# A change to a kernel

A Trainium2 kernel in raw Bass. Each change is traced through the code before it is run; then its result is given, and at the end why.

## The inputs

From the reference program:

~~~python
D_MODEL = 1024
BATCH = 1
SEQ = 512
DEPTH = 2
DEC_BATCH = 1
DEC_SEQ = 64
PAST_LEN = 512
CHUNK = 64
Q_BLOCK = 128
HEAD_DIM = 64
N_HEADS = (3 * D_MODEL // 4) // HEAD_DIM
MIX_WIDTH = N_HEADS * HEAD_DIM
MEM_WIDTH = D_MODEL // 4
N_MEM_HEADS = MEM_WIDTH // HEAD_DIM
N_MEM = 256
D_FF = -(-8 * D_MODEL // (3 * 256)) * 256
N_FOX = (DEPTH + 1) // 2
N_SB = DEPTH // 2
FOX_IN = 3 * MIX_WIDTH + N_HEADS + MEM_WIDTH
SB_IN = 3 * MIX_WIDTH + MEM_WIDTH
EPS = 1e-6
SCALE = HEAD_DIM ** -0.5
kernel_name = "fox_stickbreak_memory_streaming_step"
_drawn_inputs = setup_inputs
def setup_inputs(seed: int = 0) -> dict:
    key = jax.random.key(seed)
    ks = jax.random.split(key, 24)
    nrm = lambda k, shape, s=1.0: jax.random.normal(k, shape, jnp.float32) * s
    return {
        "x_prompt": nrm(ks[0], (BATCH, SEQ, D_MODEL)),
        "x_sample": nrm(ks[1], (DEC_BATCH, DEC_SEQ, D_MODEL)),
        "mem_prompt": nrm(ks[2], (BATCH, N_MEM, D_MODEL)),
        "cache_fox_k": nrm(ks[3], (N_FOX, DEC_BATCH, PAST_LEN, N_HEADS, HEAD_DIM)),
        "cache_fox_v": nrm(ks[4], (N_FOX, DEC_BATCH, PAST_LEN, N_HEADS, HEAD_DIM)),
        "cache_fox_logf": jax.nn.log_sigmoid(2.0 + nrm(ks[5], (N_FOX, DEC_BATCH, PAST_LEN, N_HEADS))),
        "cache_sb_k": nrm(ks[6], (N_SB, DEC_BATCH, PAST_LEN, N_HEADS, HEAD_DIM)),
        "cache_sb_v": nrm(ks[7], (N_SB, DEC_BATCH, PAST_LEN, N_HEADS, HEAD_DIM)),
        "cache_mem_k": nrm(ks[8], (DEPTH, DEC_BATCH, N_MEM, N_MEM_HEADS, HEAD_DIM)),
        "cache_mem_v": nrm(ks[9], (DEPTH, DEC_BATCH, N_MEM, N_MEM_HEADS, HEAD_DIM)),
        "g_mix": 1.0 + nrm(ks[10], (DEPTH, D_MODEL), 0.02),
        "w_in_fox": nrm(ks[11], (N_FOX, D_MODEL, FOX_IN), D_MODEL ** -0.5),
        "b_f": 2.0 + nrm(ks[12], (N_FOX, N_HEADS), 0.5),
        "w_in_sb": nrm(ks[13], (N_SB, D_MODEL, SB_IN), D_MODEL ** -0.5),
        "g_mem": 1.0 + nrm(ks[14], (DEPTH, D_MODEL), 0.02),
        "w_mem_kv": nrm(ks[15], (DEPTH, D_MODEL, 2 * MEM_WIDTH), D_MODEL ** -0.5),
        "w_out": nrm(ks[16], (DEPTH, MIX_WIDTH + MEM_WIDTH, D_MODEL), (MIX_WIDTH + MEM_WIDTH) ** -0.5),
        "g_ffn": 1.0 + nrm(ks[17], (DEPTH, D_MODEL), 0.02),
        "w_gate_up": nrm(ks[18], (DEPTH, D_MODEL, 2 * D_FF), D_MODEL ** -0.5),
        "w_down": nrm(ks[19], (DEPTH, D_FF, D_MODEL), D_FF ** -0.5),
        "g_final": 1.0 + nrm(ks[20], (D_MODEL,), 0.02),
    }
def setup_inputs(seed=0):
    import zlib
    import numpy as np
    out = dict(_drawn_inputs(seed))
    spreads = {}
    factors = {'g_mem': 2.76, 'g_ffn': 2.871, 'g_final': 8.632, 'cache_sb_k': 8.0, 'cache_sb_v': 3.172}
    for name, (base, spread) in spreads.items():
        noise = np.random.default_rng([zlib.crc32(name.encode()), seed]).standard_normal(out[name].shape)
        drawn = base * np.exp(spread * noise) if base else spread * noise
        out[name] = __import__('jax').numpy.asarray(drawn.astype(out[name].dtype))
    for name, factor in factors.items():
        out[name] = (out[name] * factor).astype(out[name].dtype)
    return out
~~~

## The kernel

This version passes the check below. Parts that the changes do not touch are left out, as marked.

~~~python
from contextlib import ExitStack
import concourse.bass as bass
import concourse.mybir as mybir
import numpy as np
from concourse.alu_op_type import AluOpType as ALU
F32 = mybir.dt.float32
F32R = mybir.dt.float32r
BF16 = mybir.dt.bfloat16
ACT = mybir.ActivationFunctionType
AX = mybir.AxisListType.X
P = 128
D_MODEL = 1024
SEQ = 512
DEC = 64
PAST = 512
DEPTH = 2
HD = 64
HEADS = 12
N_MEM = 256
# ... lines 20 to 22 left out
SCALE = HD ** -0.5
BIG = 1e30
TOK = DEC + SEQ
HALF = TOK // 2
KT = D_MODEL // P
FT = D_FF // P
PAIRS = HEADS // 2
MEM_PAIRS = MEM_HEADS // 2
QT = SEQ // P
MB = N_MEM // P
KEYS_S = PAST + DEC
SLAB = KT * P
IN_TILES = 2 + 3 * PAIRS
OUT_TILES = KT
GU_TILES = 2 * FT
CHUNKS = (6, 8, 8)
CHUNK0 = (0, 6, 14)
OUT_PAIRS = KT // 2
PRODUCTS = 7
# ... lines 42 to 49 left out
ATTNS = MEM_PAIRS + PAIRS
UNITS = 2 * QT + 1
C_ID, C_MEAN, C_FOX, C_FOXS, C_SBN, C_SBNS, C_END = 0, 128, 256, 384, 448, 576, 640
# ... lines 53 to 55 left out
def at_least(eng, sem, value):
    if not (isinstance(value, int) and value <= 0):
        eng.wait_ge(sem, value)
def build(nc, x_t, mem_t, w_mkv, w_in, w_f, w_out, w_gu, w_dn, gains, b_f, ck, cv, clf, cmk, cmv,
          consts, y_t, k_o, v_o, lf_o, mk_o, mv_o):
    ctx = ExitStack()
    region = ExitStack()
    def sb(name, shape, dt=F32, stack=ctx):
        return stack.enter_context(nc.sbuf_tensor(name, shape, dt))
# ... lines 65 to 70 left out
    cst = sb("cst", [P, C_END])
    gain = sb("gain", [P, 7 * KT])
    mk = sb("mk", [P, DEPTH, MEM_PAIRS, N_MEM])
    mv = sb("mv", [P, DEPTH, MEM_PAIRS, MB * P])
    rstd = sb("rstd", [P, TOK])
    sumsq = sb("sumsq", [P, TOK])
    work_a = sb("work_a", [P, 2, TOK])
# ... lines 78 to 92 stand in the diff
    vs = at("vs", [P, 2, QT, P])
    vc, v = ([t[:, i] for i in range(2)] for t in (vcs, vs))
# ... lines 95 to 111 stand in the diff
    o_lo = sb("o_lo", [P, KT, TOK], F32R, inner)
    inner.close()
    m_raw = sb("m_raw", [P, KT, N_MEM], F32, region)
# ... lines 115 to 119 left out
    f_lo = sb("f_lo", [P, PRODUCTS, QT, HALF], F32R)
    f_new = sb("f_new", [P, 8, HALF])
    d_raw = sb("d_raw", [P, 4, QCOLS])
# ... lines 123 to 135 stand in the diff
    turned = psum("turned", [P, 512])
    out_ps = psum("out_ps", [P, 512])
    sem = lambda name: ctx.enter_context(nc.semaphore(name))
# ... lines 139 to 141 left out
    masks_made = sem("masks_made")
# ... lines 143 to 150 left out
    score_ready = sem("score_ready")
    score_free = sem("score_free")
    exp_in = sem("exp_in")
# ... lines 154 to 156 left out
    turned_ready = sem("turned_ready")
    turned_free = sem("turned_free")
    out_ready = sem("out_ready")
    out_hi = sem("out_hi")
    out_free = sem("out_free")
    qkv_ready = sem("qkv_ready")
    cache_in = [sem(f"cache_in{i}") for i in range(2)]
    cum_in = [sem(f"cum_in{i}") for i in range(2)]
# ... lines 165 to 180 left out
    zeroed = sem("zeroed")
    gate_in = sem("gate_in")
    gate_soft = sem("gate_soft")
    cum_made = sem("cum_made")
# ... lines 185 to 206 left out
    ident = cst[:, C_ID:C_ID + P]
    mean = cst[:, C_MEAN:C_MEAN + P]
    def raw(s, par, cols=SLAB):
# ... lines 210 to 221 left out
    MEM_ROUNDS = 2 * QT + 1
    PAIR_ROUNDS = 1 + 2 * QT + 2
    LAYER_ROUNDS = MEM_PAIRS * MEM_ROUNDS + PAIRS * PAIR_ROUNDS
    class Call:
        def __init__(self, layer, half, par, mem=False, tiles=(), spread=(0,) * UNITS, fill=0):
            self.layer, self.par, self.mem = layer, par, mem
            self.a = a = half * 2 + par
            self.last = isinstance(a, int) and a == ATTNS - 1
            self.stick = layer == 1 and not mem
            self.pair = None if mem else a - MEM_PAIRS
# ... lines 232 to 241 stand in the diff
            self.cums = half * 64
            self.tiles = tiles
            self.slabs = [fill * 6 + (layer_slab(layer) + t) for t, _ in tiles]
# ... lines 245 to 250 left out
        def sample_out(self):
            return score[:, 0, 0:P] if self.last else out_ps[:, 0:P]
        def buf(self, u):
            return (self.par + u) % 2
        def used(self, u):
            return self.use + (u + 1)
        def parts(self, u):
            w = self.width(u)
            if w > 512:
                return [(score[:, self.buf(u), 0:PAST], slice(0, PAST)), (out_ps[:, 0:DEC], slice(PAST, w))]
            return [(score[:, self.buf(u), 0:w], slice(0, w))]
# ... lines 262 to 274 stand in the diff
        last = Call(layer, ATTNS // 2 - 1, 1, False, [(IN_TILES, "o"), (IN_TILES + 1, "o")],
                    (0, 1, 2, 1, 1, 0, 0, 1, 1) + (1,) * 7)
        call(mem0, None, mem1)
        call(mem1, mem0, pair0)
        call(pair0, mem1, pair(1, 1, 8))
        with eng.Fori(0, (PAIRS - 2) // 2) as i:
            odd, even = pair(i + 1, 1, 8, i), pair(i + 2, 0, 11, i)
            call(odd, pair(i + 1, 0, 5, i), even)
            call(even, odd, pair(i + 2, 1, 14, i))
        call(last, pair(ATTNS // 2 - 1, 0, 5), None)
    def f_tile(j):
        chunk = max(c for c in range(len(CHUNKS)) if CHUNK0[c] <= j)
# ... lines 287 to 290 left out
    TAIL = ((5, 4), (3, 2), (6, 5), (4, 3), (7, 6))
# ... lines 292 to 304 left out
    def _(sp):
        def slab(s, par, src, cols=SLAB):
            if isinstance(s, int) and s in SPARE:
                sp.dma_start(raw(s, par), src).then_inc(spare_in[s - 2], 16)
                return
            at_least(sp, wlo_made, s - 7 if isinstance(s, int) and s < 10 else s - 1)
# ... lines 311 to 325 stand in the diff
                for hd in range(2):
                    row = cum_dram[bass.ds(c.pair * 2 + hd, 1), :]
                    sp.dma_start(ckb[par][:, hd, :], row[:, KEYS_S:].to_broadcast([P, SEQ])) \
# ... lines 329 to 334 stand in the diff
            tiles = slice(n * KT // 2, (n + 1) * KT // 2)
            sp.dma_start(m_raw[:, tiles, :], mem_t[:, tiles, :]).then_inc(mem_in[n], 16)
        slab(1, 1, w_mkv[0, 1])
        sp.dma_start(cst[:, :], consts).then_inc(const_in, 16)
        for s in range(2, 4):
            slab(s, s % 2, w_mkv[0, s])
        sp.dma_start(x[:, :, :], x_t).then_inc(x_in, 16)
        for s in range(4, MKV_SLABS):
            slab(s, s % 2, w_mkv[1, s % MKV_TILES])
        sp.dma_start(wf_raw[:, :], w_f).then_inc(wf_in, 16)
        sp.dma_start(bias_f[:, :], b_f).then_inc(wf_in, 16)
        sp.dma_start(lf[:, 0:PAST], clf).then_inc(clf_in, 16)
        for layer in range(DEPTH):
# ... lines 348 to 351 left out
            if layer:
                sp.wait_ge(d_done, LAYER_PRODUCTS * layer)
            else:
                sp.wait_ge(wlo_made, MKV_SLABS)
            cache(layer, 0, 0, True)
# ... lines 357 to 371 stand in the diff
                    slab(i * 2 + (s0 + IN_TILES + j), j,
                         w_out[layer, bass.ds(i * 2 + j, 1)].rearrange("a p c -> (a p) c"))
            def gate_up(t):
                slab(gu_slab(layer) + t, t % 2, w_gu[layer, 2 * f_tile(t // 2) + t % 2])
            def blocks(chunk, m):
# ... lines 377 to 379 left out
                if pair:
                    sp.wait_ge(dlo_made, (pair - 1) * PRODUCTS + 1)
                    sp.wait_ge(sums_made, (pair - 1) * 4 + 3)
# ... lines 383 to 423 left out
    def _(pool):
        def low(s, par, cols=SLAB):
            pool.wait_ge(whi_made, s + 1)
            pool.tensor_tensor(w_lo[par][:, 0:cols], raw(s, par, cols),
                               w_hi[par][:, 0:cols].bitcast(F32), ALU.subtract).then_inc(wlo_made, 1)
        def add_square(norm, m):
            if m:
                if m > 1:
                    pool.wait_ge(sq_added, norm * (KT - 1) + m - 1)
                pool.wait_ge(sq_made, norm * KT + m + 1)
                pool.tensor_tensor(sumsq[:, :], sumsq[:, :], work_c[:, m % 2, :], ALU.add) \
                    .then_inc(sq_added, 1)
# ... lines 436 to 442 stand in the diff
        for n in range(2):
            tiles = slice(n * KT // 2, (n + 1) * KT // 2)
# ... lines 445 to 456 left out
        for layer in range(DEPTH):
# ... lines 458 to 527 left out
    def _(pe):
# ... lines 529 to 540 left out
        def product(s, t, par, tpar, hi, lo, kts=KT, k0=0, first=True, last=True, before=None):
# ... lines 542 to 554 left out
        def turn_mem(s):
# ... lines 556 to 560 left out
            mm.then_inc(turned_ready, 1)
        for s in range(MKV_SLABS):
# ... lines 563 to 565 left out
            if s == 1:
                pe.wait_ge(const_in, 16)
                pe.wait_ge(m_sum_made, 1)
                for h in range(2):
                    pe.matmul(score[:, h, 0:P], mean, m_sum[:, h * P:(h + 1) * P],
# ... lines 571 to 600 stand in the diff
            for j in range(blocks):
                mm = pe.transpose(turned[:, j * P:(j + 1) * P], tile[:, j * P:(j + 1) * P], ident)
            if beside is not None:
                mm = pe.transpose(turned[:, blocks * P:(blocks + 1) * P], beside, ident)
            mm.then_inc(turned_ready, 1)
        def turn(c, u):
            pe.wait_ge(probs_ready, c.unit + (u + 1))
            turn_blocks(c.turned_round(u), work_b[:, c.buf(u), :], c.width(u) // P,
                        vf_z[:, 0:P] if u == 0 and not c.mem else None)
        def turn_rest(c):
# ... lines 611 to 632 stand in the diff
                               start=(j == 0), stop=(c.mem and j == count - 1))
            if not c.mem:
                mm = pe.matmul(c.sample_out(), vn[c.par][:, :], pts[:, QT * P:],
                               start=False, stop=True)
            mm.then_inc(out_ready, 1)
        def attention(c, prev, nxt):
            done = [0]
            def fill(pieces):
                for g in range(done[0], done[0] + pieces):
# ... lines 642 to 645 left out
                    if c.tiles[n][1] == "o":
                        row = (PAIRS, PAIRS + 1, 0, 1, 2, 3, 4)[k]
                        if row == 4:
                            pe.wait_ge(out_free, c.out)
                        passes(slot, row, o_hi[:, row, :], o_lo[:, row, :], slot, k == 0, False)
                    else:
                        mm = passes(slot, k, xg_hi[:, k, :], xg_lo[:, k, :], slot, k == 0, k == KT - 1)
                        if k == KT - 1:
                            mm.then_inc(slab_done, 1)
# ... lines 655 to 693 stand in the diff
                    if n == 0:
                        fill(2)
        for layer in range(DEPTH):
# ... lines 697 to 702 left out
            if layer == 0:
                pe.wait_ge(wf_lo_made, 1)
                pe.wait_ge(score_free, LAYER_USE[layer] + 2)
                for h in range(2):
                    for k in range(KT):
                        parts = ((wf_hi, xg_hi), (wf_hi, xg_lo), (wf_lo, xg_hi))
                        for n, (w, a) in enumerate(parts):
                            mm = pe.matmul(score[0:HEADS, h, 0:HALF], w[:, k * HEADS:(k + 1) * HEADS],
                                           a[:, k, h * HALF:(h + 1) * HALF],
# ... lines 712 to 726 stand in the diff
            with pe.Fori(1, OUT_TILES // 2) as i:
                for j in range(2):
# ... lines 729 to 735 left out
            def down(chunk, m):
                pair, kts = d_pair(layer, chunk, m), CHUNKS[chunk] // 2
                for r in range(PRODUCTS):
# ... lines 739 to 751 left out
                    for k in range(kts):
# ... lines 753 to 757 left out
                        for q, (w, a) in enumerate(((hi, f_hi), (hi, f_lo), (lo, f_hi))):
                            mm = pe.matmul(bank, w, a[:, f, k, :], start=(k == 0 and q == 0 and r in (0, 1, 3)),
                                           stop=(k == kts - 1 and q == 2), skip_group_check=True)
                    mm.then_inc(d_done, 1)
            for chunk, count in enumerate(CHUNKS):
                first, last = max(1, CHUNK0[chunk] // 2), (CHUNK0[chunk] + count) // 2
                with pe.Fori(first, last) as i:
                    for j in range(4):
# ... lines 766 to 772 stand in the diff
        pe.wait_ge(sq_made, KT * (2 * DEPTH + 1))
        pe.wait_ge(score_free, LAYER_USE[DEPTH])
        for h in range(2):
            cols = slice(h * HALF, (h + 1) * HALF)
            pe.matmul(score[:, h, 0:HALF], mean, sumsq[:, cols], start=True, stop=False)
            pe.matmul(score[:, h, 0:HALF], mean, work_c[:, (KT - 1) % 2, cols],
                      start=False, stop=True).then_inc(score_ready, 1)
    @block.scalar
    def _(act):
        def high(s, par, cols=SLAB):
# ... lines 783 to 788 left out
        def factor(use, width=TOK):
# ... lines 790 to 827 left out
        for s in range(MKV_SLABS):
# ... lines 829 to 839 left out
            if s == 6:
                act.wait_ge(wf_in, 32)
                act.activation(wf_hi[:, :], wf_raw[:, :], ACT.Copy).then_inc(wf_hi_made, 1)
            for m in X_BESIDE[s]:
# ... lines 844 to 850 stand in the diff
            act.wait_ge(score_ready, c.used(u))
            for z, cols in c.parts(u):
                act.activation(work_c[:, b, cols], z, ACT.Abs)
            act.drain()
            flat = work_c[:, b, 0:w]
            act.activation(flat, flat, ACT.Exp, scale=-1.0)
            act.drain()
            act.activation(flat, flat, ACT.Ln, bias=1.0).then_inc(soft_ready, 1)
        def exponential(c, u):
            b, w = c.buf(u), c.width(u)
            act.wait_ge(exp_in, c.unit + (u + 1))
# ... lines 862 to 880 stand in the diff
            if not c.mem:
                copy_round(c.turned_round(u) + 1, pts[:, QT * P:], turned[:, 0:P])
# ... lines 883 to 895 stand in the diff
                softplus(c, 0)
            for u in range(UNITS):
                if c.stick and u + 1 < UNITS:
                    softplus(c, u + 1)
                if u + 1 == UNITS and nxt is not None and nxt.stick:
                    softplus(nxt, 0)
# ... lines 902 to 916 stand in the diff
                        high(c.slabs[n] + 1, (c.tiles[n][0] + 1) % 2)
                if u == 1 and not c.mem:
# ... lines 919 to 921 left out
                        .then_inc(kv_stored, 16)
                    act.dma_start(v_o[c.layer, pair].rearrange("a p c -> (a p) c"), vf[:, :]) \
# ... lines 924 to 931 stand in the diff
            factor(LAYER_USE[layer])
            if layer == 0:
# ... lines 934 to 936 left out
                act.drain()
                act.activation(soft, soft, ACT.Exp, scale=-1.0)
                act.drain()
                act.activation(soft, soft, ACT.Ln, bias=1.0).then_inc(gate_soft, 1)
                act.wait_ge(cum_made, 1)
# ... lines 942 to 955 stand in the diff
                if m < OUT_TILES - 1:
                    high(s0 + IN_TILES + m + 2, m % 2)
# ... lines 958 to 1033 left out
    def _(dve):
# ... lines 1035 to 1076 left out
        def tile_out(slab, tpar, outs):
            dve.wait_ge(slab_done, slab + 1)
            for out, rows, scale in outs:
                src = acc[rows, tpar, :, 0:HALF]
                if scale is None:
                    last = dve.tensor_tensor(halves(out), src, halves(rstd[rows, :]), ALU.mult)
                else:
                    last = dve.scalar_tensor_tensor(out=halves(out), in0=src, scalar=scale,
                                                    in1=halves(rstd[rows, :]), op0=ALU.mult, op1=ALU.mult)
            return last
        def queries(slab, tpar, par, scale):
            dve.wait_ge(slab_done, slab + 1)
            for hd in range(2):
# ... lines 1090 to 1100 stand in the diff
                dve.wait_ge(soft_ready, c.pair * UNITS + (u + 1))
                tail = work_c[:, b, 0:w]
                for z, cols in c.parts(u):
                    dve.scalar_tensor_tensor(out=work_a[:, b, cols], in0=z, scalar=0.0, in1=work_c[:, b, cols],
                                             op0=ALU.max, op1=ALU.add)
                dve.drain()
                dve.tensor_tensor_scan(tail[:, ::-1], wide[:, ::-1], wide[:, ::-1], 0.0,
                                       ALU.add, ALU.bypass)
                dve.drain()
                for z, cols in c.parts(u):
                    last = dve.tensor_tensor(work_a[:, b, cols], z, work_c[:, b, cols], ALU.subtract)
                last.then_inc(exp_in, 1)
                dve.drain()
# ... lines 1114 to 1138 stand in the diff
            dve.reciprocal(inv[:, b:b + 1], total[:, b:b + 1])
            dve.drain()
            dve.tensor_scalar(work_b[:, b, 0:w], work_b[:, b, 0:w], inv[:, b:b + 1], None,
                              ALU.mult).then_inc(probs_ready, 1)
# ... lines 1143 to 1156 stand in the diff
            par = 0 if c.mem else 1 - c.par
            if what == "q":
                last = queries(slab, t % 2, par, -SCALE if c.layer == 0 else SCALE)
            elif what == "k":
                last = tile_out(slab, t % 2, [(kb[par][:, PAST:], slice(0, P), None)])
            else:
                if not c.mem:
                    dve.wait_ge(kv_stored, (c.a + (c.layer * PAIRS - 1)) * 32)
# ... lines 1165 to 1169 left out
            dve.sem_inc(acc_free, 1)
        def attention(c, prev, nxt):
            if prev is None:
                front(c, 0)
            for u in range(UNITS):
# ... lines 1175 to 1177 left out
                if u + 1 < UNITS:
                    front(c, u + 1)
                elif nxt is not None:
# ... lines 1181 to 1195 stand in the diff
            queries(s0, 0, 0, -SCALE).then_inc(qkv_ready, 1)
            dve.drain()
            dve.sem_inc(acc_free, 1)
            if layer == 0:
                y = work_a[0:HEADS, 0, :]
                dve.wait_ge(score_ready, LAYER_USE[layer] + 4)
                dve.tensor_tensor(halves(y), score[0:HEADS, :, 0:HALF], halves(rstd[0:HEADS, :]), ALU.mult)
                dve.drain()
                dve.sem_inc(score_free, 2)
                dve.wait_ge(wf_in, 32)
                dve.tensor_scalar(y, y, bias_f[:, 0:1], None, ALU.add).then_inc(gate_in, 1)
                dve.wait_ge(gate_soft, 1)
                dve.scalar_tensor_tensor(out=lf[:, PAST:], in0=y, scalar=0.0, in1=work_b[0:HEADS, 0, :],
                                         op0=ALU.min, op1=ALU.subtract)
# ... lines 1210 to 1225 stand in the diff
                dve.tensor_tensor(halves(x[:, m, :]), acc[:, m % 2, :, 0:HALF], halves(x[:, m, :]),
                                  ALU.add).then_inc(x_new, 1)
                dve.drain()
                dve.sem_inc(acc_free, 1)
# ... lines 1230 to 1331 left out
    rows, cols = w.shape
# ... lines 1333 to 1338 left out
    qs, ks = np.arange(P)[:, None] % DEC, np.arange(DEC)[None, :]
# ... lines 1340 to 1347 left out
def kernel(x_prompt, x_sample, mem_prompt, cache_fox_k, cache_fox_v, cache_fox_logf, cache_sb_k,
# ... lines 1349 to 1352 left out
    A = np.asarray
# ... lines 1354 to 1357 left out
    fox, stick = A(w_in_fox)[0], A(w_in_sb)[0]
# ... lines 1359 to 1387 left out
    outs = {
        "y_t": (P, KT, TOK),
        "k_o": (DEPTH, PAIRS, P, TOK),
        "v_o": (DEPTH, PAIRS, P, TOK),
        "lf_o": (HEADS, TOK),
        "mk_o": (DEPTH, MEM_PAIRS, P, N_MEM),
# ... lines 1394 to 1407 left out
    sample, prompt = slice(0, DEC), slice(DEC, TOK)
# ... lines 1409 to 1415 left out
~~~

## The check

Each version is built for the chip and then run in the instruction-level simulator with its race detector on. The run must end, and the outputs must be finite and agree with the reference within bounds. A version can fail by a data race, a semaphore race, a deadlock, NaN or inf, wrong values, a read of memory that it has not written, or a refusal by the build. The simulator fills memory that was never written with NaN and refuses most reads of bytes that still belong to an earlier tile. The race detector takes semaphore waits and drains, with what follows from them, as order. Queue order serves between TensorE's matmuls and transposes, except in the row-tile case below; on another engine it does not order a compute instruction's write after an earlier compute instruction's read, whatever the distance. It also counts as data races, when nothing orders them, two engines on one PSUM bank and 32-partition quadrant, reads included; two matmuls from different row tiles of one tiling mode into one bank and quadrant; and two Pool instructions in which different Q7 cores both read or both write the same 16 partitions, the cores being counted from each operand's start partition. A wait on an engine's compute instruction covers its earlier compute instructions. Most reads of SBUF or PSUM bytes last written under another tensor's name are refused, padding included.

## Change 1, to the kernel above

~~~diff
--- before.py
+++ after.py
@@ -78,15 +78,14 @@
     work_b = sb("work_b", [P, 2, TOK])
     work_c = sb("work_c", [P, 2, TOK])
     ident_b = sb("ident_b", [P, P], BF16)
-    mask_b = sb("mask_b", [P, P + DEC], BF16)
+    mask_b = sb("mask_b", [P, 2, P + DEC], BF16)
     eps = sb("eps", [P, 1])
     least = sb("least", [P, 2])
     total = sb("total", [P, 2])
     inv = sb("inv", [P, 2])
-    cq = sb("cq", [P, QT, HEADS])
-    cq_s = sb("cq_s", [P, PAIRS])
     at = lambda name, shape, dt=F32: sb(name, shape, dt, region)
-    qz = [at(f"qz{i}", [P, 2, TOK]) for i in range(2)]
+    qb = at("qb", [P, 2, TOK])
+    q = [qb[:, i, :] for i in range(2)]
     qs = [at(f"qs{i}", [P, 2 * DEC]) for i in range(2)]
     kb = [at(f"kb{i}", [P, PAST + TOK]) for i in range(2)]
     vcs = at("vcs", [P, 2, QT, P])
@@ -95,17 +94,17 @@
     vn = [at(f"vn{i}", [P, P]) for i in range(2)]
     vf_z = at("vf_z", [P, DEC + TOK])
     vf = vf_z[:, DEC:]
-    pt = at("pt", [P, QT, SEQ])
+    pt = [at(f"pt{i}", [P, QT, SEQ]) for i in range(2)]
     pts = at("pts", [P, QT * P + P])
     gates = at("gates", [P, 2, 2, SEQ])
     ckb = [gates[:, i] for i in range(2)]
-    ckbs = [at(f"ckbs{i}", [P, KEYS_S]) for i in range(2)]
-    cum = at("cum", [HEADS, PAST + TOK])
+    ckbs_cum = at("ckbs_cum", [P, 2 * KEYS_S])
+    ckbs = [ckbs_cum[:, i * KEYS_S:(i + 1) * KEYS_S] for i in range(2)]
+    cum = ckbs_cum[0:HEADS, 0:PAST + TOK]
     wf_raw = at("wf_raw", [P, KT * HEADS])
     wf_hi = at("wf_hi", [P, KT * HEADS], F32R)
     wf_lo = at("wf_lo", [P, KT * HEADS], F32R)
     bias_f = at("bias_f", [HEADS, 1])
-    dup = sb("dup", [HEADS, P], F32, region)
     lf = sb("lf", [HEADS, PAST + TOK], F32, region)
     inner = ExitStack()
     o_hi = sb("o_hi", [P, KT, TOK], F32R, inner)
@@ -123,13 +122,13 @@
     d_sum = sb("d_sum", [P, 2, QCOLS])
     d_hi = sb("d_hi", [P, RING, QCOLS], F32R)
     d_lo = sb("d_lo", [P, RING, QCOLS], F32R)
-    spare = [tile[:, 0:SLAB] for tile in (qz[0][:, :, :].rearrange("p h c -> p (h c)"),
-                                          qz[1][:, :, :].rearrange("p h c -> p (h c)"), kb[0], kb[1],
+    spare = [tile[:, 0:SLAB] for tile in (qb[:, :, :].rearrange("p i c -> p (i c)"),
+                                          pt[1][:, :, :].rearrange("p j c -> p (j c)"), kb[0], kb[1],
                                           vcs[:, :, :, :].rearrange("p i j c -> p (i j c)"),
                                           vs[:, :, :, :].rearrange("p i j c -> p (i j c)"))]
-    mvt = pt[:, :, 0:N_MEM]
+    mvt = pt[0][:, :, 0:N_MEM]
     m_sum = sumsq[:, 0:N_MEM]
-    m_sq = pt[:, :, :].rearrange("p j (a c) -> p (j a) c", a=2)
+    m_sq = pt[0][:, :, :].rearrange("p j (a c) -> p (j a) c", a=2)
     psum = lambda name, shape: ctx.enter_context(nc.psum_tensor(name, shape, F32))
     acc = psum("acc", [P, 2, 2, 512])
     score = psum("score", [P, 2, 512])
@@ -232,10 +231,10 @@
             self.o_tile = PAIRS + a if mem else a - MEM_PAIRS
             self.unit = (a + layer * ATTNS) * UNITS
             self.use = attn_use(layer, a)
-            start = 2 * DEPTH + 1 + layer * LAYER_ROUNDS
+            start = 2 * DEPTH + layer * LAYER_ROUNDS
             self.round = a * MEM_ROUNDS + start if mem else \
                 a * PAIR_ROUNDS + (start + MEM_PAIRS * (MEM_ROUNDS - PAIR_ROUNDS))
-            self.out = (a + layer * ATTNS) * 3
+            self.out = (a + layer * ATTNS) * 2
             self.qkv = layer * IN_TILES + a + 1 if mem else a * 3 + (layer * IN_TILES - 1)
             self.qk = self.qkv if mem else self.qkv - 1
             self.caches = (half + (layer * ATTNS // 2 + 1)) * 32
@@ -262,13 +261,13 @@
         def width(self, u):
             if u == 2 * QT:
                 return N_MEM if self.mem else KEYS_S
-            return N_MEM if self.mem else (u % QT + 1) * P
+            return N_MEM if self.mem else (u // 2 + 1) * P
         def turned_round(self, u):
             return self.round + (u if self.mem else u + 1)
     def calls(eng, layer, call):
         def pair(half, par, t, fill=0):
             return Call(layer, half, par, False, [(t + c, "qkv"[c]) for c in range(3)],
-                        (2, 2, 4, 3, 3, 2, 3, 3, 2), fill)
+                        (1, 3, 3, 3, 2, 3, 2, 3, 4), fill)
         mem0 = Call(layer, 0, 0, True, [(2, "k")], (1,) * 8 + (0,))
         mem1 = Call(layer, 0, 1, True, [(3, "q"), (4, "v")], (2,) * 7 + (1, 1))
         pair0 = pair(1, 0, 5)
@@ -311,15 +310,13 @@
             sp.dma_start(w_raw[:, par, 0:cols], src).then_inc(w_arrived[par], 16)
         def cache(layer, half, par, mem):
             c = Call(layer, half, par, mem)
-            at_least(sp, out_ready, 0 if layer == 0 and mem else c.out - 3)
+            at_least(sp, out_ready, 0 if layer == 0 and mem else c.out - (2 if mem else 3))
             if mem:
                 sp.dma_start(kb[par][:, 0:N_MEM], cmk[layer, par]).then_inc(cache_in[par], 16)
                 sp.dma_start(vc[par][:, 0:MB, :], cmv[layer, par].rearrange("p (j c) -> p j c", j=MB)) \
                     .then_inc(cache_in[par], 16)
                 return
             sp.dma_start(kb[par][:, 0:PAST], ck[layer, bass.ds(c.pair, 1)].rearrange("a p c -> (a p) c")) \
-                .then_inc(cache_in[par], 16)
-            sp.dma_start(vc[par][:, :, :], cv[layer, bass.ds(c.pair, 1)].rearrange("a p (j c) -> (a p) j c", j=QT)) \
                 .then_inc(cache_in[par], 16)
             if layer == 0:
                 sp.wait_ge(cum_out, 16)
@@ -329,6 +326,9 @@
                         .then_inc(cum_in[par], 16)
                     sp.dma_start(ckbs[par][hd * HD:(hd + 1) * HD, :],
                                  row[:, 0:KEYS_S].to_broadcast([HD, KEYS_S])).then_inc(cum_in[par], 16)
+            sp.wait_ge(out_ready, c.out - 2)
+            sp.dma_start(vc[par][:, :, :], cv[layer, bass.ds(c.pair, 1)].rearrange("a p (j c) -> (a p) j c", j=QT)) \
+                .then_inc(cache_in[par], 16)
         slab(0, 0, w_mkv[0, 0])
         sp.dma_start(gain[:, :], gains).then_inc(gain_in, 16)
         for n in range(2):
@@ -357,15 +357,15 @@
             cache(layer, 0, 1, True)
             for t in range(2, 8):
                 slab(s0 + t, t % 2, w_in[layer, t])
-                if t in (5, 6):
-                    cache(layer, 1, t - 5, False)
+                if t in (5, 7):
+                    cache(layer, 1, t // 7, False)
             with sp.Fori(0, (PAIRS - 2) // 2) as i:
                 for par in range(2):
                     for c in range(3):
                         t = 8 + 3 * par + c
                         slab(i * 6 + (s0 + t), t % 2,
                              w_in[layer, bass.ds(i * 6 + t, 1)].rearrange("a p c -> (a p) c"))
-                        if c == 1:
+                        if c == 2:
                             cache(layer, i + 2, par, False)
             with sp.Fori(0, OUT_TILES // 2) as i:
                 for j in range(2):
@@ -436,7 +436,7 @@
         def zero_rows(layer):
             tiles = [vf_z[:, 0:DEC]]
             for par in range(2):
-                tiles += [qz[par][HD:P, 0, :], qz[par][0:HD, 1, :], qs[par][HD:P, 0:DEC], qs[par][0:HD, DEC:]]
+                tiles += [qs[par][HD:P, 0:DEC], qs[par][0:HD, DEC:]]
             for n, tile in enumerate(tiles):
                 pool.memset(tile, 0.0).then_inc(zeroed, 1)
                 pool.wait_ge(zeroed, len(tiles) * layer + n + 1)
@@ -571,30 +571,37 @@
                               start=True, stop=True).then_inc(score_ready, 1)
             if s and (s - 1) % MKV_TILES >= 2:
                 turn_mem(s - 1)
-        def scores(c, u):
-            if u == 0:
+        def mask_on(c, u, out):
+            mask = mask_b[:, int(c.stick), P:] if u == 2 * QT else mask_b[:, int(c.stick), 0:P]
+            width = mask.shape[-1]
+            return pe.matmul(out[:, out.shape[-1] - width:], ident_b[:, :], mask, start=False, stop=True)
+        def scores(c, i):
+            if i == 0:
                 pe.wait_ge(qkv_ready, c.qk)
-            sample = u == 2 * QT
-            hd, i = divmod(u, QT)
-            if sample:
-                pe.wait_ge(cache_in[c.par], c.caches)
-                query = qs[c.par][:, :]
-                if not c.mem:
-                    pe.wait_ge(out_free, c.out + 1)
-                keys, own = kb[c.par], 0
-            else:
-                query = qz[c.par][:, hd, DEC + i * P:DEC + (i + 1) * P]
-                keys, own = (mk[:, c.layer, c.par, :], 0) if c.mem else (kb[c.par], KEYS_S)
-            pe.wait_ge(score_free, c.use + (u - 1))
-            parts = c.parts(u)
+            pe.wait_ge(score_free, c.use + 2 * i)
+            keys, own = (mk[:, c.layer, c.par, :], 0) if c.mem else (kb[c.par], KEYS_S)
+            cols = slice(DEC + i * P, DEC + (i + 1) * P)
+            outs = [score[:, c.buf(2 * i + hd), 0:c.width(2 * i)] for hd in range(2)]
+            for hd in range(2):
+                rows = slice(hd * HD, (hd + 1) * HD)
+                mm = pe.matmul(outs[hd], q[c.par][rows, cols], keys[rows, own:own + c.width(2 * i)],
+                               start=True, stop=c.mem)
+                if c.mem:
+                    mm.then_inc(score_ready, 1)
+            if not c.mem:
+                for hd in range(2):
+                    mask_on(c, 2 * i + hd, outs[hd]).then_inc(score_ready, 1)
+        def scores_sample(c):
+            pe.wait_ge(cache_in[c.par], c.caches)
+            if not c.mem:
+                pe.wait_ge(out_free, c.out)
+            pe.wait_ge(score_free, c.use + (2 * QT - 1))
+            parts = c.parts(2 * QT)
             for n, (out, cols) in enumerate(parts):
-                masked = c.stick and n == len(parts) - 1
-                mm = pe.matmul(out, query, keys[:, own + cols.start:own + cols.stop],
-                               start=True, stop=not masked)
-            if c.stick:
-                mask = mask_b[:, P:] if sample else mask_b[:, 0:P]
-                out, width = parts[-1][0], mask.shape[-1]
-                mm = pe.matmul(out[:, out.shape[-1] - width:], ident_b[:, :], mask, start=False, stop=True)
+                mm = pe.matmul(out, qs[c.par][:, :], kb[c.par][:, cols],
+                               start=True, stop=c.mem or n < len(parts) - 1)
+            if not c.mem:
+                mm = mask_on(c, 2 * QT, parts[-1][0])
             mm.then_inc(score_ready, 1)
         def turn_blocks(n, tile, blocks, beside=None):
             pe.wait_ge(turned_free, n)
@@ -611,22 +618,24 @@
             if not c.mem:
                 turn_blocks(c.turned_round(2 * QT) + 1,
                             work_b[:, c.buf(2 * QT), KEYS_S - P:KEYS_S], 1)
-        def values(c, hd):
-            pe.wait_ge(turned_free, c.turned_round(QT * (hd + 1) - 1) + 1)
-            if hd and not c.mem:
+        def values(c):
+            pe.wait_ge(turned_free, c.turned_round(2 * QT - 1) + 1)
+            if not c.mem:
                 pe.wait_ge(score_free, c.used(2 * QT))
-            at_least(pe, out_free, c.out + hd)
+            at_least(pe, out_free, c.out)
             count = MB if c.mem else QT
             for j in range(count):
                 c0 = 0 if c.mem else j * P
-                val = mv[:, c.layer, c.par, j * P:(j + 1) * P] if c.mem else v[c.par][:, j, :]
-                mm = pe.matmul(out_ps[:, c0:SEQ], val, pt[:, j, c0:SEQ], start=(j == 0),
-                               stop=(j == count - 1), skip_group_check=True)
+                for hd in range(2):
+                    rows, cols = slice(hd * HD, (hd + 1) * HD), slice(j * P + hd * HD, j * P + (hd + 1) * HD)
+                    val = mv[:, c.layer, c.par, cols] if c.mem else v[c.par][:, j, rows]
+                    mm = pe.matmul(out_ps[rows, c0:SEQ], val, pt[hd][:, j, c0:SEQ], start=(j == 0),
+                                   stop=(j == count - 1), skip_group_check=True)
             mm.then_inc(out_ready, 1)
         def values_sample(c):
             pe.wait_ge(turned_free, c.turned_round(2 * QT) + (1 if c.mem else 2))
             if not c.last:
-                pe.wait_ge(out_free, c.out + 2)
+                pe.wait_ge(out_free, c.out + 1)
             count = MB if c.mem else QT
             for j in range(count):
                 mm = pe.matmul(c.sample_out(), vc[c.par][:, j, :], pts[:, j * P:(j + 1) * P],
@@ -655,39 +664,38 @@
                 done[0] += pieces
             if prev is None:
                 scores(c, 0)
-                scores(c, 1)
             for u in range(UNITS):
                 pieces = c.spread[u]
                 half = pieces // 2
                 fill(pieces - half)
                 if u == 0 and prev is not None:
                     turn(prev, 2 * QT)
-                    values(prev, 1)
+                    values(prev)
                     turn_rest(prev)
                 if u == 1 and not c.mem:
                     pe.wait_ge(qkv_ready, c.qkv)
                     turn_blocks(c.round, vf[:, DEC:], QT)
-                if u == 1 and prev is not None:
+                if u == 3 and prev is not None:
                     values_sample(prev)
-                if u == QT + 1:
-                    values(c, 0)
                 fill(half)
                 if u:
                     turn(c, u - 1)
-                if u + 2 < UNITS:
-                    scores(c, u + 2)
-                elif nxt is not None:
-                    scores(nxt, u + 2 - UNITS)
+                if u in (0, 2, 4):
+                    scores(c, u // 2 + 1)
+                elif u == 6:
+                    scores_sample(c)
+                elif u == 7 and nxt is not None:
+                    scores(nxt, 0)
             if nxt is None:
                 fill(2)
                 turn(c, 2 * QT)
                 fill(1)
-                values(c, 1)
+                values(c)
                 turn_rest(c)
                 fill(1)
                 values_sample(c)
                 fill(1)
-                pe.wait_ge(out_free, c.out + 3)
+                pe.wait_ge(out_free, c.out + 2)
                 for n in range(2):
                     passes(n, PAIRS - 1, o_hi[:, PAIRS - 1, :], o_lo[:, PAIRS - 1, :], n, False, True) \
                         .then_inc(slab_done, 1)
@@ -712,15 +720,7 @@
                                            start=(k == 0 and n == 0), stop=(k == KT - 1 and n == 2))
                     mm.then_inc(score_ready, 1)
             product(s0 + 1, t0 + 1, 1, 1, xg_hi, xg_lo)
-            if layer == 0:
-                pe.wait_ge(cum_made, 1)
-                pe.wait_ge(turned_free, 2 * DEPTH)
-                for i in range(QT):
-                    pe.transpose(turned[:, i * HEADS:(i + 1) * HEADS],
-                                 cum[:, KEYS_S + i * P:KEYS_S + (i + 1) * P], ident[0:HEADS, 0:HEADS])
-                pe.transpose(turned[:, QT * HEADS:(QT + 1) * HEADS], dup[:, :],
-                             ident[0:HEADS, 0:HEADS]).then_inc(turned_ready, 1)
-            pe.wait_ge(zeroed, 9 * (layer + 1))
+            pe.wait_ge(zeroed, 5 * (layer + 1))
             pe.wait_ge(masks_made, 1)
             calls(pe, layer, attention)
             so, to = s0 + IN_TILES, t0 + IN_TILES
@@ -766,7 +766,7 @@
                         product(i * 4 + (sg + j), i * 4 + (tg + j), j % 2, j % 2, xg_hi, xg_lo)
                 if chunk == 0:
                     pe.wait_ge(score_free, attn_use(layer, ATTNS) + 2)
-                    pe.wait_ge(turned_free, 2 * DEPTH + 1 + (layer + 1) * LAYER_ROUNDS)
+                    pe.wait_ge(turned_free, 2 * DEPTH + (layer + 1) * LAYER_ROUNDS)
                 for m in range(OUT_PAIRS):
                     down(chunk, m)
         pe.wait_ge(sq_added, (KT - 1) * (2 * DEPTH + 1) - 1)
@@ -844,7 +844,8 @@
                 split_x(0, m, 0)
         act.wait_ge(const_in, 16)
         act.activation(ident_b[:, :], ident, ACT.Copy)
-        act.activation(mask_b[:, :], cst[:, C_SBN:C_END], ACT.Copy).then_inc(masks_made, 1)
+        act.activation(mask_b[:, :, :].rearrange("p a c -> p (a c)"), cst[:, C_FOX:C_END], ACT.Copy) \
+            .then_inc(masks_made, 1)
         copy_mem(MKV_SLABS - 1)
         def softplus(c, u):
             b, w = c.buf(u), c.width(u)
@@ -862,19 +863,23 @@
             if c.stick:
                 act.activation(work_b[:, b, 0:w], work_a[:, b, 0:w], ACT.Exp).then_inc(probs_ready, 1)
             else:
-                act.activation(work_b[:, b, 0:w], work_a[:, b, 0:w], ACT.Exp, bias=least[:, b:b + 1],
+                src = score[:, b, 0:w] if c.mem else work_a[:, b, 0:w]
+                act.activation(work_b[:, b, 0:w], src, ACT.Exp, bias=least[:, b:b + 1],
                                scale=-1.0, accum_out=total[:, b:b + 1]).then_inc(exp_out, 1)
+                if c.mem:
+                    act.drain()
+                    act.sem_inc(score_free, 1)
         def copy_round(n, out, src):
             act.wait_ge(turned_ready, n + 1)
             act.activation(out, src, ACT.Copy).then_inc(turned_free, 1)
         def copy_turned(c, u):
             n = c.width(u) // P
             if u < 2 * QT:
-                i = u % QT
+                i, hd = divmod(u, 2)
                 if u == 0 and not c.mem:
                     act.wait_ge(turned_ready, c.turned_round(u) + 1)
                     act.activation(vn[c.par][:, :], turned[:, P:2 * P], ACT.Copy)
-                copy_round(c.turned_round(u), pt[:, 0:n, i * P:(i + 1) * P],
+                copy_round(c.turned_round(u), pt[hd][:, 0:n, i * P:(i + 1) * P],
                            turned[:, 0:n * P].rearrange("p (j q) -> p j q", j=n))
                 return
             copy_round(c.turned_round(u), pts[:, 0:n * P], turned[:, 0:n * P])
@@ -883,13 +888,14 @@
         def out_high(c, n):
             act.wait_ge(out_ready, c.out + (n + 1))
             tile = bass.ds(c.o_tile, 1)
+            if n == 0:
+                act.activation(o_hi[:, tile, DEC:], out_ps[:, :].rearrange("p (a c) -> p a c", a=1),
+                               ACT.Copy).then_inc(out_hi, 1)
+                return
             for hd in range(2):
-                if n != 1 - hd:
-                    rows = slice(hd * HD, (hd + 1) * HD)
-                    cols = slice(0, DEC) if n == 2 else slice(DEC, TOK)
-                    src = c.sample_out()[rows, hd * DEC:(hd + 1) * DEC] if n == 2 else out_ps[rows, :]
-                    last = act.activation(o_hi[rows, tile, cols],
-                                          src.rearrange("p (a c) -> p a c", a=1), ACT.Copy)
+                rows = slice(hd * HD, (hd + 1) * HD)
+                src = c.sample_out()[rows, hd * DEC:(hd + 1) * DEC]
+                last = act.activation(o_hi[rows, tile, 0:DEC], src.rearrange("p (a c) -> p a c", a=1), ACT.Copy)
             last.then_inc(out_hi, 1)
         def attention(c, prev, nxt):
             if prev is None and c.stick:
@@ -902,15 +908,14 @@
                 exponential(c, u)
                 if u == 0 and prev is not None:
                     copy_turned(prev, 2 * QT)
-                    out_high(prev, 1)
+                if u == 1 and prev is not None:
+                    out_high(prev, 0)
                 if u == 1 and not c.mem:
                     copy_round(c.round, v[c.par][:, :, :], turned[:, :].rearrange("p (j c) -> p j c", j=QT))
                 if u:
                     copy_turned(c, u - 1)
-                if u == 1 and prev is not None:
-                    out_high(prev, 2)
-                if u == QT + 1:
-                    out_high(c, 0)
+                if u == 4 and prev is not None:
+                    out_high(prev, 1)
                 if u in c.starts:
                     n = c.starts.index(u)
                     if c.tiles[n][0] != IN_TILES + 1:
@@ -924,8 +929,8 @@
                         .then_inc(kv_stored, 16)
             if nxt is None:
                 copy_turned(c, 2 * QT)
+                out_high(c, 0)
                 out_high(c, 1)
-                out_high(c, 2)
         for layer in range(DEPTH):
             s0 = layer_slab(layer)
             high(s0 + 2, 0)
@@ -942,14 +947,6 @@
                 act.dma_start(cum_dram, cum[:, :]).then_inc(cum_out, 16)
                 act.dma_start(lf_o, lf[:, PAST:]).then_inc(lf_stored, 16)
             if layer == 0:
-                act.wait_ge(turned_ready, 2 * DEPTH + 1)
-                act.activation(cq[:, :, :], turned[:, 0:QT * HEADS].rearrange("p (i h) -> p i h", i=QT),
-                               ACT.Copy)
-                for hd in range(2):
-                    rows = slice(hd * HD, (hd + 1) * HD)
-                    last = act.activation(cq_s[rows, :],
-                                          turned[rows, QT * HEADS + hd:(QT + 1) * HEADS:2], ACT.Copy)
-                last.then_inc(turned_free, 1)
                 act.wait_ge(mem_stored, 16 * MKV_SLABS)
             calls(act, layer, attention)
             for m in range(OUT_TILES):
@@ -1090,11 +1087,10 @@
                 rows, cols = slice(hd * HD, (hd + 1) * HD), slice(hd * DEC, (hd + 1) * DEC)
                 dve.scalar_tensor_tensor(out=qs[par][rows, cols], in0=acc[rows, tpar, 0, 0:DEC], scalar=scale,
                                          in1=rstd[rows, 0:DEC], op0=ALU.mult, op1=ALU.mult)
-            return tile_out(slab, tpar, [(qz[par][0:HD, 0, :], slice(0, HD), scale),
-                                         (qz[par][HD:P, 1, :], slice(HD, P), scale)])
+            return tile_out(slab, tpar, [(q[par], slice(0, P), scale)])
         def front(c, u):
             b, w, sample = c.buf(u), c.width(u), u == 2 * QT
-            hd, i = divmod(u, QT)
+            i, hd = divmod(u, 2)
             wide = work_a[:, b, 0:w]
             if c.stick:
                 dve.wait_ge(probs_ready, c.unit + (u - 1))
@@ -1114,25 +1110,22 @@
                 dve.sem_inc(score_free, 1)
                 return
             dve.wait_ge(score_ready, c.used(u))
+            lowest = least[:, b:b + 1]
             if c.mem:
-                dve.tensor_copy(wide, score[:, b, 0:w])
-            else:
-                if u == 0:
-                    dve.wait_ge(cum_in[c.par], c.cums)
-                if sample:
-                    gate_q, gate_k = cq_s[:, bass.ds(c.pair, 1)], ckbs[c.par]
-                else:
-                    gate_q, gate_k = cq[:, i, bass.ds(c.pair * 2 + hd, 1)], ckb[c.par][:, hd, :]
-                for z, cols in c.parts(u):
-                    dve.scalar_tensor_tensor(out=work_a[:, b, cols], in0=z, scalar=gate_q,
-                                             in1=gate_k[:, cols], op0=ALU.subtract, op1=ALU.add)
-                dve.drain()
-                const, n = (C_FOXS, DEC) if sample else (C_FOX, P)
-                diag = work_a[:, b, w - n:w]
-                dve.tensor_tensor(diag, diag, cst[:, const:const + n], ALU.add)
+                dve.tensor_reduce(lowest, score[:, b, 0:w], AX, ALU.min).then_inc(exp_in, 1)
+                return
+            if u == 0:
+                dve.wait_ge(cum_in[c.par], c.cums)
+            gate_k = ckbs[c.par] if sample else ckb[c.par][:, hd, :]
+            dve.wait_ge(masks_made, 1)
+            for n, (z, cols) in enumerate(c.parts(u)):
+                if n:
+                    dve.drain()
+                last = dve.tensor_tensor_reduce(work_a[:, b, cols], z, gate_k[:, cols], 1.0, lowest if n else 3e38,
+                                                ALU.add, ALU.min, lowest)
+            last.then_inc(exp_in, 1)
             dve.drain()
             dve.sem_inc(score_free, 1)
-            dve.tensor_reduce(least[:, b:b + 1], wide, AX, ALU.min).then_inc(exp_in, 1)
         def normalize(c, u):
             b, w = c.buf(u), c.width(u)
             dve.wait_ge(exp_out, c.unit + (u + 1))
@@ -1143,14 +1136,15 @@
         def out_low(c, n):
             dve.wait_ge(out_hi, c.out + (n + 1))
             tile = bass.ds(c.o_tile, 1)
+            if n == 0:
+                dve.tensor_tensor(o_lo[:, tile, DEC:], out_ps[:, :].rearrange("p (a c) -> p a c", a=1),
+                                  o_hi[:, tile, DEC:].bitcast(F32), ALU.subtract).then_inc(out_free, 1)
+                return
             for hd in range(2):
-                if n != 1 - hd:
-                    rows = slice(hd * HD, (hd + 1) * HD)
-                    cols = slice(0, DEC) if n == 2 else slice(DEC, TOK)
-                    src = c.sample_out()[rows, hd * DEC:(hd + 1) * DEC] if n == 2 else out_ps[rows, :]
-                    last = dve.tensor_tensor(o_lo[rows, tile, cols],
-                                             src.rearrange("p (a c) -> p a c", a=1),
-                                             o_hi[rows, tile, cols].bitcast(F32), ALU.subtract)
+                rows = slice(hd * HD, (hd + 1) * HD)
+                src = c.sample_out()[rows, hd * DEC:(hd + 1) * DEC]
+                last = dve.tensor_tensor(o_lo[rows, tile, 0:DEC], src.rearrange("p (a c) -> p a c", a=1),
+                                         o_hi[rows, tile, 0:DEC].bitcast(F32), ALU.subtract)
             last.then_inc(out_free, 1)
         def fill_out(c, n):
             (t, what), slab = c.tiles[n], c.slabs[n]
@@ -1181,15 +1175,13 @@
                     front(nxt, 0)
                 if not c.stick and not early:
                     normalize(c, u)
-                if u < 2 and prev is not None:
-                    out_low(prev, u + 1)
-                if u == QT + 1:
-                    out_low(c, 0)
+                if u in (2, 5) and prev is not None:
+                    out_low(prev, u // 5)
                 if u in c.ends and c.tiles[0][1] != "o":
                     fill_out(c, c.ends.index(u))
             if nxt is None:
+                out_low(c, 0)
                 out_low(c, 1)
-                out_low(c, 2)
         for layer in range(DEPTH):
             s0 = layer_slab(layer)
             dve.wait_ge(rstd_made, 2 * layer + 2)
@@ -1210,16 +1202,12 @@
                 dve.drain()
                 dve.wait_ge(clf_in, 16)
                 for c0, c1 in ((0, KEYS_S), (KEYS_S, PAST + TOK)):
-                    dve.tensor_tensor_scan(cum[:, c0:c1], lf[:, c0:c1], lf[:, c0:c1], 0.0,
-                                           ALU.add, ALU.bypass)
-                dve.drain()
-                dve.tensor_copy(dup[:, 0:DEC], cum[:, PAST:KEYS_S])
-                dve.tensor_copy(dup[:, DEC:P], cum[:, PAST:KEYS_S]).then_inc(cum_made, 1)
+                    last = dve.tensor_tensor_scan(cum[:, c0:c1], lf[:, c0:c1], lf[:, c0:c1], 0.0,
+                                                  ALU.add, ALU.bypass)
+                last.then_inc(cum_made, 1)
             queries(s0 + 1, 1, 1, -SCALE).then_inc(qkv_ready, 1)
             dve.drain()
             dve.sem_inc(acc_free, 1)
-            if layer == 0:
-                dve.wait_ge(turned_free, 2 * DEPTH + 1)
             calls(dve, layer, attention)
             def residual(slab, m):
                 dve.wait_ge(slab_done, slab + 1)
~~~

### Trace

1. Hunks in order.
- Tensors: `mask_b` doubles; `cq`, `cq_s`, `dup` go; `qz` becomes `qb`/`q`; `pt` becomes two tensors; `cum` and `ckbs` share `ckbs_cum`.
- Spares: `spare[0]` is `qb`, `spare[1]` is `pt[1]`; `mvt` and `m_sq` use `pt[0]`.
- `Call`: `start` drops 1, `out` is 2 per call, units become (block, head), spread is (1,3,3,3,2,3,2,3,4).
- SP: the `vc` load moves behind `out_ready`; cache positions move.
- Pool: 5 zeroed tiles instead of 9.
- PE: `scores` issues two 64-row products plus masks; `scores_sample` is new; `values` is one round; unit schedule changes.
- ACT: both masks are copied, mem exponentials read PSUM and free `score`, and out steps fall to two.
- DVE: `tensor_tensor_reduce` replaces add/mask/reduce, the row gate goes, out steps fall to two.

2. Space. In the region, `qz` 9216 to `qb` 4608, `pt` 8192 to 16384, and `cum` 4352 plus `dup` 512 go: net -1280 bytes. Outside it `mask_b` +384, `cq`/`cq_s` -216. Growth is trivial.

3. Does `cum` fit and survive? It needs 1088 columns of 1152. DVE scans write it, ACT waits `cum_made` and stores it with `cum_out`; SP waits `cum_out` 16 before the first `ckbs` load. No reader of `cum` remains after that. Closed. `spare` slices need 1024 columns: `qb` has 1152, `pt[1]` 2048.

4. Is the gate maths kept? Old value: z - cq + ck + mask. cq is constant along a row, and `exp(least - wide)` divided by its sum is unchanged by a row shift. `cst[:, C_FOX:C_END]` is 384 columns = 2 x 192; index 0 gives fox 128 plus 64, index 1 the stick masks. Identity times 1e30 stays finite in bf16 and fp32. `masks_made` is waited by PE. The mask lands on the last 128 columns, or on `out_ps[:, 0:64]` for the sample. Same values.

5. Row tiles. Head 0 uses partitions 0-63 and bank `buf(2i)`; head 1 uses 64-127 and the other bank. With par 0 that is banks 0 and 1 for every i; the next call swaps them, after `score_free >= nxt.use`. The mask products are full-height, another tiling mode, later in queue. The Trainium skill's tensor engine page says matmuls complete in program order, so the mem increments for hd 0 and 1 are in order too. No two row tiles meet in one bank unsynchronised.

6. Score counts. `scores(c, i)` overwrites units 2i-2 and 2i-1 and waits `use + 2i`, both freed. The sample (unit 8) waits `use + 7`, unit 6 freed in the same bank; unit 7 lies in the other. `scores(nxt, 0)` waits `use + 9`. Exact.

7. Can ACT and DVE increments of `score_free` mix? Mem units are freed by ACT, pair units by DVE. DVE's first pair0 free follows `score_ready` of a product PE issued after `score_free >= pair0.use`, hence after all mem frees. At the layer start the reverse switch is covered by `c.use`. Mem: DVE reduce, `exp_in`, ACT read, drain, increment; no bank overlap between the readers.

8. Values. M=64 outputs go to partitions 0-63 and 64-127 of `out_ps`, full-height rows. The Trainium skill's PSUM page gives the zero region as bank x written quadrants, so the two `start` flags do not disturb each other. j=0 covers all 512 columns; block j reads `pt[hd][:, j, j*128:]`, written for every i >= j.

9. Is `pt` overwritten early? `values(prev)` runs at PE u=0; ACT at u=1 executes `out_high(prev, 0)`, waiting its `out_ready`, before `copy_turned(c, 0)`. `pts` and `vn` are kept until `out_high(prev, 1)` at u=4, long before the next `pts` write. Ordered.

10. `out_ps`: `values` waits `out_free` c.out, `values_sample(prev)` waits +1 from DVE u=2, and `scores_sample` at u=6 waits c.out from DVE u=5. The sample's 64 columns are consumed before `values`, by `score_free >= used(8)`. The last call puts its sample in score bank 0 (unit 7, freed), and PE waits `c.out + 2` afterwards.

11. Rounds: four mem turns are 2*DEPTH, and the removed gate round was the fifth. A pair call has 1 + 8 + 2 = 11. `values` waits round + 9, `values_sample` round + 11. Matches.

12. Deadlock at spread. Cumulative pieces 1,4,7,10,12,15,17,20,24: q ends at u=3, k at u=6, v at u=8. PE's `scores(nxt, 0)` at u=7 needs k, which DVE evacuates at u=6. For mem at u=0, `scores(c, 1)` needs ACT `exponential(c, 1)`; ACT's earlier copy of prev's sample needs `turn(prev, 8)` and, for a pair, `turn_rest`, both issued before that wait. At u=2 `turn(c, 1)` likewise precedes `scores(c, 2)`. No cycle.

13. SP. For a=2, `kb` waits `out_ready` 1 and `vc` waits 2, met in mem1 at u=3; slab 5 is already issued, slab 6 is wanted in pair0. For a=3 the wait of 4 is met in pair0 u=3 and slab 8 is wanted at u=6. For a=4 the wait of 6 is met in pair1 u=3, slab 11 at u=6. For a=7 it is 12, in a=6 u=3. `kb` at `c.out - 3` follows `values(a-2)`, thus its sample scores and gate reads. Layer 1 mem waits 14 and 16, both complete sets.

14. `least` and `work_a`: front(u+2) comes after normalize(u), which waits `exp_out`. `work_b` is rewritten only after its copy round. Pool tiles are 1 + 2*2 = 5, PE waits 5 per layer; `q` is written on all 128 rows, so it needs no zeros.

15. `tensor_tensor_reduce`: one PSUM and one SBUF input, a min seeded by 3e38, then by `lowest` after a drain. Operands are legal by memory. The Trainium skill does not say how the builder treats an operand seed; nothing printed contradicts it.

16. Last call: row 4 is the seventh piece, at u=8, with `out_free` c.out from u=5.

17. Forecast: no fault follows from the printed lines. The riskiest new access is `copy_turned(c, 0)` into `pt[0]` behind `values(prev)`, closed by `out_high(prev, 0)` ahead of it; the new reduce instruction keeps some doubt.

Verdict before the run: it passes the check (chance of passing: 72 in 100).

### Result

The version deadlocked.

~~~text
DeadlockException: Deadlock detected!
simulate(): machine quiescent with 32 timeline(s) still parked — deadlock:
  core 0 I-10500: parked on SemWait { wait: SyncWait { sync_type: semaphore, id: 119, ant_name: Some("score_ready"), wait_mode: sem_ge_imm, wait_value: Some(101), wait_reg: None }, receive_overhead_ns: 8 }
  core 0 I-1247: parked on SemWait { wait: SyncWait { sync_type: semaphore, id: 115, ant_name: Some("whi_made"), wait_mode: sem_ge_reg, wait_value: None, wait_reg: Some("Pool_tmp_1244") }, receive_overhead_ns: 35 }
  core 0 I-13551: parked on SemWait { wait: SyncWait { sync_type: semaphore, id: 122, ant_name: Some("exp_out"), wait_mode: sem_ge_imm, wait_value: Some(90), wait_reg: None }, receive_overhead_ns: 7 }
  core 0 I-500: parked on SemWait { wait: SyncWait { sync_type: semaphore, id: 127, ant_name: Some("out_ready"), wait_mode: sem_ge_imm, wait_value: Some(19), wait_reg: None }, receive_overhead_ns: 0 }
  core 0 I-5850: parked on SemWait { wait: SyncWait { sync_type: semaphore, id: 120, ant_name: Some("score_free"), wait_mode: sem_ge_imm, wait_value: Some(100), wait_reg: None }, receive_overhead_ns: 29 }
[cut]
~~~

## Trying a fix

The wait for `score_free` 100 is `scores(pair0, 0)` in layer 1, issued by PE at u=7 of `mem1`; 101 is that call's `used(0)`, waited in `softplus(nxt, 0)`. `exp_out` 90 is `mem1`'s ninth unit, (1 + 8) * 9 + 9, in DVE's `normalize`. Before the change DVE freed a mem score in `front`, and `scores` for unit 0 waited only `use - 1`. Now `exponential` on ACT frees mem scores, and the paired `scores` waits for all 100. But at u=8 ACT runs `softplus(nxt, 0)` before `exponential(c, 8)`, whose increment is the hundredth: ACT waits for PE, PE for ACT. Step 12 missed this order. ACT must free unit 8 before waiting for the next call's scores. Lowering PE's wait would let head 1 overwrite unit 8's bank.

~~~diff
--- before.py
+++ after.py
@@ -904,7 +904,7 @@
                 if c.stick and u + 1 < UNITS:
                     softplus(c, u + 1)
+                exponential(c, u)
                 if u + 1 == UNITS and nxt is not None and nxt.stick:
                     softplus(nxt, 0)
-                exponential(c, u)
                 if u == 0 and prev is not None:
                     copy_turned(prev, 2 * QT)
~~~

`exponential(mem1, 8)` needs only `exp_in` from `front(mem1, 8)`, which DVE reaches at u=7, so `score_free` reaches 100, PE issues both heads, and `softplus` then finds 101. Between stick calls the swap is safe: DVE's `front(c, 8)` already frees the score, and the two functions write `work_b` and `work_c`. No count or space changes. The stick pairs under the new schedule and the final values have not yet been exercised, which is the main doubt. Chance of passing: 77 in 100.

The patched version passed the check.

The patched version passed. It was not run on a chip. The run confirms that ACT's order was the fault. The patch cures it: ACT frees the last memory unit before it waits for the next call's scores. The swap also covers stick-to-stick seams, where the old order was harmless; that order is given up, and a test on `c.mem` would have kept it.

## Why change 1 failed

The deciding rule comes from the code: two in-order instruction streams each wait for an increment that stands later in the other. In layer 0 `stick` is false, so no `softplus` stands ahead of the release there. A chip would hang too, since no instruction that is still free to run can meet either wait (not run on a chip).

The trace in hindsight. Step 12 went wrong. It closed with "No cycle" after testing ACT's order only at u=0 and u=2; for `scores(nxt, 0)` at u=7 it checked only that the k tile was ready. Step 6 had the exact count, "`scores(nxt, 0)` waits `use + 9`", and step 7 noted that "Mem units are freed by ACT", yet the two were never joined at the seam. Step 7 considered `pair0` after the memory calls only for mixed increments.

The printed ACT loop has `softplus(nxt, 0)` ahead of `exponential(c, u)` when `u + 1 == UNITS`, so joining steps 6 and 7 there would have given the cycle before any run. Step 17's forecast that no fault follows from the printed lines was wrong for the same reason. Its choice of riskiest access, `pt[0]`, was misplaced, and its doubt about the new reduce instruction was not borne out: the patched version keeps that instruction and passed.

To carry over. When a change moves the release of a buffer to another engine, or raises the count a producer waits for, list the releasing engine's instructions ahead of the release at every call-to-call seam and in each layer variant, and check that none waits, directly or through another engine, for an increment that the producer makes only after its own wait for that release.
